# A change to a kernel

A Trainium2 kernel in raw Bass. Each change is traced through the code before it is run; then its result is given, and at the end why.

## The inputs

From the reference program:

~~~python
D_MODEL = 1024
BATCH = 1
SEQ = 256
DEPTH = 2
CTX_LEN = 256
GRID_W = 64
N_MIXERS = 2
EXPAND = 2
D_INNER = EXPAND * D_MODEL
MLSTM_HEADS = 4
MLSTM_HEAD_DIM = D_INNER // MLSTM_HEADS
CHUNK = 64
CONV_K = 3
FOURIER_GROUPS = 8
FOURIER_GROUP_DIM = D_INNER // FOURIER_GROUPS
N_MLSTM_LAYERS = (DEPTH + 1) // 2
N_FOURIER_LAYERS = DEPTH // 2
LAST_MLSTM = ((DEPTH - 1) // N_MIXERS) * N_MIXERS
EPS = 1e-6
H = MLSTM_HEADS
DH = MLSTM_HEAD_DIM
N_EVEN = (DEPTH + 1) // 2
N_ODD = DEPTH // 2
D_A = D_MODEL // 2
A_CONV = 3
D_B = D_MODEL // 2
POOL_WINDOWS = (2, 4, 8, 16)
POOL_GROUPS = len(POOL_WINDOWS)
POOL_GC = D_B // POOL_GROUPS
EV_IN = 3 * D_A + D_B
EV_MIX = D_A + D_B
D_C = D_MODEL // 2
HEAD_DIM = 64
H_C = D_C // HEAD_DIM
Q_BLOCK = 128
D_D = D_MODEL // 2
D_CONV = 31
OD_IN = 3 * D_C + H_C + 2 * D_D
OD_MIX = D_C + D_D
D_FF = int(math.ceil((8 * D_MODEL / 3) / 256) * 256)
ALPHA = (2.0 * DEPTH) ** 0.25
BETA = (8.0 * DEPTH) ** -0.25
LN_EPS = 1e-5
def setup_inputs(seed=0):
    out = dict(first_inputs(seed))
    for name, value in second_inputs(seed + 1).items():
        if name != "x":
            out[name + "_2"] = value
    return out
def setup_inputs(seed=0):
    import zlib
    import numpy as np
    out = dict(_drawn_inputs(seed))
    spreads = {}
    factors = {'m_conv_b': 2.893,
     'm_b_i': 21.848,
     'od_forget_b_2': 39.488,
     'od_dw_b_2': 8.0,
     'od_cn_g_2': 6.015,
     'od_cn_b_2': 21.749}
    for name, (base, spread) in spreads.items():
        noise = np.random.default_rng([zlib.crc32(name.encode()), seed]).standard_normal(out[name].shape)
        drawn = base * np.exp(spread * noise) if base else spread * noise
        out[name] = __import__('jax').numpy.asarray(drawn.astype(out[name].dtype))
    for name, factor in factors.items():
        out[name] = (out[name] * factor).astype(out[name].dtype)
    return out
~~~

## The kernel

This version passes the check below. Parts that the changes do not touch are left out, as marked.

~~~python
from contextlib import ExitStack
import numpy as np
import concourse.bass as bass
from concourse import mybir
F32 = mybir.dt.float32
F32R = mybir.dt.float32r
ALU = mybir.AluOpType
ACT = mybir.ActivationFunctionType
AX = mybir.AxisListType
P = 128
D = 1024
KD = D // P
SEQ = 256
# ... lines 14 to 17 left out
HEADS = 4
DH = E // HEADS
# ... lines 20 to 24 left out
FF = 2816
KF = FF // P
HALF = 512
KH = HALF // P
# ... lines 29 to 35 stand in the diff
LN_EPS = 1e-5
NEG = -1e30
RING = 2
DFT_H = GD // 2 + 1
DFT_C = 2 * DFT_H
UNROLL = 4
SLOT = 2048
# ... lines 43 to 46 left out
STARTS = {}
_at = 0
for _name, _n in (("xm", N_XM), ("qk", N_QK), ("oz", N_OZ), ("mout", N_MOUT),
                  ("fin", N_FIN), ("fout", N_FOUT), ("evin", N_EVIN), ("evout", N_EVOUT),
                  ("ffi0", N_FFI), ("ffo0", N_FFO), ("odin", N_ODIN), ("odout", N_ODOUT),
                  ("ffi1", N_FFI), ("ffo1", N_FFO)):
    STARTS[_name] = _at
# ... lines 54 to 56 left out
ODIN_BLOCKS = (0, 1, 2, 3, 4, 6, 5, 7, 8, 9)
# ... lines 58 to 93 left out
def since(kind, name):
    total = 0
    for other, (n, centred, split, keep) in NORMS.items():
        if other == name:
            return total
        total += {"mean": centred, "centred": centred * n, "var": 1, "root": 1, "hi": split * n,
                  "split": split * n, "out": keep * n}.get(kind, n)
class Chain:
    def __init__(self, eng, sem):
        self.eng, self.sem, self.base, self.n = eng, sem, 0, 0
    def step(self, ins):
        ins.then_inc(self.sem, 1)
        self.n += 1
    def join(self, back=0):
        self.eng.wait_ge(self.sem, self.base + self.n - back)
    def enter(self, i, per):
        self.start, self.per = self.n, per
        self.base, self.n = i * per + self.start, 0
    def leave(self, rounds):
        assert self.n == self.per, (self.n, self.per)
        self.base, self.n = 0, self.start + rounds * self.per
def program(nc, w_in, x_in, ctx_in, vec_in, vec2_in, cst_in, dft_in, fsel_in, row_in, out):
    with ExitStack() as ctx:
        sems = {}
        def S(name):
            if name not in sems:
                sems[name] = ctx.enter_context(nc.semaphore(name))
            return sems[name]
        def tensors(stack):
            return lambda name, shape, dtype=F32: stack.enter_context(nc.sbuf_tensor(name, list(shape), dtype))
# ... lines 124 to 135 left out
        ones_h = sb("ones_h", (P, P))
# ... lines 137 to 195 left out
        fourier = ExitStack()
        dft_room = tensors(fourier)("dft_parts", (P, 4 * (DFT_C + 3 * SEQ)), F32R)
        fourier.close()
# ... lines 199 to 201 left out
        g_hi = sc("g_hi", (P, KF, SEQ), F32R)
        g_lo = sc("g_lo", (P, KF, SEQ), F32R)
        sq = sc("sq", (P, KD, SEQ))
        gate = sc("gate", (P, 2, SEQ))
        gated = sc("gated", (P, 4, SEQ))
        vec2 = sc("vec2", (P, VECS2))
        pad_a = sc("pad_a", (P, KH, 32 + SEQ))
        third = ExitStack()
        st = tensors(third)
        dft = st("dft", (P, 2, DFT_C + 3 * SEQ))
        pq = [st(f"pq_{part}", (P, 2, 2, DFT_C), F32R) for part in ("hi", "lo")]
        zf = st("zf", (P, KE, SEQ))
        third.close()
        third = ExitStack()
        st = tensors(third)
        pad_b = st("pad_b", (P, KH, 32 + SEQ))
        pad_c = st("pad_c", (P, KH, 32 + SEQ))
        pad_d = st("pad_d", (P, KH, 32 + SEQ))
# ... lines 220 to 225 stand in the diff
        frow = sc("frow", (FH, 5, SEQ))
        fsel = sc("fsel", (FH, FH, P))
        stat = sc("stat", (P, 3, 2 * FH))
        second.close()
        ps = ctx.enter_context(nc.psum_tensor("ps", [P, 8, 512], F32))
        def vcol(name, k=0, n=1):
            if name in VEC:
                return vec[:, bass.ds(VEC[name][0] + k, n)]
            return vec2[:, bass.ds(VEC2[name][0] + k, n)]
# ... lines 235 to 237 left out
        ident = cc("ident")
        gate_w = vcol("gate_w", 0, 48 * 16).rearrange("p (c g) -> p c g", g=16)
        forget_w = vcol("forget_w", 0, KD * FH).rearrange("p (k f) -> p k f", f=FH)
# ... lines 241 to 247 left out
        conv_mean, conv_var = ps[:, 2, 0:SEQ], ps[:, 3, 0:SEQ]
# ... lines 249 to 258 left out
        def _(sp):
            def load(q):
                if q >= RING:
                    sp.wait_ge(S("lo_ready"), 2 * (q - RING) + 2)
                sp.dma_start(ring[:, q % RING, :], w_in[block_of(q)]).then_inc(loaded[q % RING], 16)
            def load_ada(a):
# ... lines 265 to 269 left out
                at = a if a < N_ADA0 else a + STARTS["mout"]
                sp.dma_start(ada_home(n), w_in[at]).then_inc(ada_loaded[n], 16)
# ... lines 272 to 285 left out
            def load_rest(a, z):
                with sp.Fori(a // RING, z // RING) as i:
                    for s in range(RING):
                        sp.wait_ge(S("lo_ready"), i * (2 * RING) + 2 * (s - RING) + 2)
# ... lines 290 to 299 left out
            for half in range(2):
                k = slice(half * KD // 2, (half + 1) * KD // 2)
                sp.wait_ge(S("norm_out"), since("out", "ffn1") + (half + 1) * KD // 2)
# ... lines 303 to 305 left out
        def _(pe):
            mm = nc.tensor.matmul
            def slot(q0, body, t, u, i=0):
                for half in range(2):
                    pe.wait_ge(S("lo_ready"), i * (2 * UNROLL) + (2 * (q0 + u) + half + 1))
                    body(t, u % 4, (q0 + u) % 2, half)\
                        .then_inc(S("slot_done") if half else S("half_used"), 1)
            def walk(n, q0, body):
                for t in range(min(n, UNROLL)):
                    slot(q0, body, t, t)
                at = UNROLL
                if n // UNROLL > 2:
# ... lines 318 to 320 left out
                    at = n // UNROLL * UNROLL
# ... lines 322 to 328 left out
            def project(n, name, x, moved, norm=None, before=0, last_slot=None):
                def body(t, u, s, half):
# ... lines 331 to 334 left out
                    for k in range(4 * half, 4 * half + 4):
                        if norm is not None and isinstance(t, int) and t == 0:
                            pe.wait_ge(S("norm_split"), since("split", norm) + k + 1)
# ... lines 338 to 356 left out
            def column_sum(dst, weight, src, n, ready, done, before=0):
                for k in range(n):
                    if ready is not None:
                        pe.wait_ge(ready, before + k + 1)
                    last = mm(dst, weight, src(k), start=(k == 0), stop=(k == n - 1))
                last.then_inc(done, 1)
            pe.wait_ge(S("silc_ready"), 1)
            def ada_rows(a):
# ... lines 365 to 367 left out
                late = a >= N_ADA0
                at, count = (a - N_ADA0, N_ADA1) if late else (a, N_ADA0)
# ... lines 370 to 376 left out
            def ada_turn(late):
                if not late:
                    pe.wait_ge(S("fold_ready"), 1)
                pe.wait_ge(S("ada_moved"), late + 1)
# ... lines 381 to 393 left out
            def xm_slot(t):
                u = t % 2
                for half in range(2):
                    pe.wait_ge(S("lo_ready"), 2 * (STARTS["xm"] + t) + half + 1)
# ... lines 398 to 413 left out
            for hd in range(HEADS):
                for part in range(2):
                    for half in range(2):
                        pe.wait_ge(S("lo_ready"), 2 * (STARTS["qk"] + 2 * hd + part) + half + 1)
# ... lines 418 to 462 left out
            pe.wait_ge(S("v_moved"), 4 * HEADS)
# ... lines 464 to 466 left out
            def oz_half(t, half):
                if half == 0 and t >= 2:
                    pe.wait_ge(S("oz_moved"), t - 1)
                pe.wait_ge(S("lo_ready"), 2 * (STARTS["oz"] + t) + half + 1)
# ... lines 471 to 476 left out
            def mout_half(t, half):
                c = 2 * t + half
                if t == 0 and half == 0:
                    pe.wait_ge(S("oz_moved"), N_OZ)
                    pe.wait_ge(S("heads_moved"), HEADS - 1)
                pe.wait_ge(S("lo_ready"), 2 * (STARTS["mout"] + t) + half + 1)
# ... lines 483 to 495 left out
            def columns():
                pe.wait_ge(S("g_ready"), 1)
                pe.wait_ge(S("scores_moved"), HEADS)
# ... lines 499 to 504 left out
            def spread(hd):
                if hd:
                    pe.wait_ge(S("diag_ready"), hd)
# ... lines 508 to 512 left out
                mm(ps[:, 1, :], sel, room[:, 6:8, :], start=True, stop=True).then_inc(S("spread_done"), 1)
# ... lines 514 to 546 left out
            for n in range(HEADS):
                at = 11 + 6 * n
# ... lines 549 to 595 left out
            accumulate(N_FOUT, "fout", (g_hi, g_lo), lambda c, t: pe.wait_ge(S("fy_split"), c // 2 + 1))
# ... lines 597 to 604 left out
            accumulate(N_EVOUT, "evout", (g_hi, g_lo), lambda c, t: pe.wait_ge(S("evmix_split"), max(c + 1, KH)))
# ... lines 606 to 612 left out
            def forget():
                pe.wait_ge(S("norm_out"), since("out", "ffn0") + KD)
# ... lines 615 to 618 left out
            def odd_in(t, u, s, half):
                if half == 0 and t >= 2:
                    pe.wait_ge(S("odin_moved"), t - 1)
# ... lines 622 to 625 left out
                for k in range(4 * half, 4 * half + 4):
                    if t == 0:
                        pe.wait_ge(S("norm_split"), since("split", "ffn0") + k + 1)
# ... lines 629 to 632 left out
                            w, x = [a[:, k, b * P:(b + 1) * P] for a in (x_hi, x_lo)], \
                                [a[:, s, k, :] for a in wide_tiles]
                        last = triple(ps[:, t % 2, b * SEQ:(b + 1) * SEQ], w, x, k == 0 and b == 0, k == KD - 1)
                return last
# ... lines 637 to 642 stand in the diff
                    mm(ps[:, bank, at:at + n], U[:, hd, t * P:(t + 1) * P], U[:, FH + hd, 0:n],
                       start=True, stop=False, skip_group_check=True)
                    last = mm(ps[:, bank, at + n - P:at + n], ident, cc("mask_b"), start=False, stop=True,
                              skip_group_check=True)
                last.then_inc(S("logits_done"), 1)
            def turn(hd):
                pe.wait_ge(S("prob_ready"), hd + 1)
                if hd >= 2:
                    pe.wait_ge(S("probT_moved"), hd - 1)
                b = 2 + hd % 2
                nc.tensor.transpose(ps[:, b, 0:P], logit[:, hd, 0, 0:P], ident)
                nc.tensor.transpose(ps[:, b, P:2 * P], logit[:, hd, 1, 0:P], ident)
                nc.tensor.transpose(ps[:, b, 3 * P:4 * P], logit[:, hd, 1, P:2 * P], ident)\
                    .then_inc(S("probT_done"), 1)
            def attend(hd):
                pe.wait_ge(S("probT_moved"), hd + 1)
                b, c = hd % 2, hd // 2
                if hd % 2 == 0:
# ... lines 661 to 675 stand in the diff
                    pe.wait_ge(S("odin_moved"), 6)
                if t == 8:
                    pe.wait_ge(S("odin_moved"), 8)
                for hd in ((0, 1, 2), (3,), (4, 5, 6), (7,))[t - 6] if t >= 6 else ():
# ... lines 680 to 686 left out
            def mixed_slot(t):
                def body(t, u, s, half):
                    c = (KH + 2 * t + half) % (2 * KH)
                    if t == 0 and half == 1:
# ... lines 691 to 699 stand in the diff
                        pe.wait_ge(S("conv_split"), c + 1)
                    for m in range(KD):
                        last = triple(acc[:, m, :], [w[:, s, half, m * P:(m + 1) * P] for w in deep_tiles],
                                      [a[:, c, :] for a in (g_hi, g_lo)],
                                      t == 0 and half == 0 and m % 2 == 0, half == 1)
                        if t == N_ODOUT - 1 and half == 1 and m in (1, 3, 5):
                            last.then_inc(S("bank_summed"), 1)
                    return last
                slot(STARTS["odout"], body, t, t)
            pe.wait_ge(S("exp_ready"), FH)
# ... lines 710 to 718 stand in the diff
            feed_forward(1)
        @block.scalar
        def _(act):
            do = nc.scalar.activation
            chain = Chain(act, S("act_order"))
            def hi(q, i=0, per=0):
                if isinstance(q, int) and q >= SLOTS:
                    return
                act.wait_ge(loaded[q % RING], i * (16 * per // RING) + (q // RING + 1) * 16)
                for half in range(2):
                    if q >= 2:
                        act.wait_ge(S("slot_done" if half else "half_used"), i * per + (q - 1))
                    part = slice(half * SLOT // 2, (half + 1) * SLOT // 2)
                    do(w_hi[:, q % 2, part], ring[:, q % RING, part], ACT.Copy).then_inc(S("hi_ready"), 1)
# ... lines 733 to 735 left out
            def units(n, name, body=None):
# ... lines 737 to 745 left out
                at = UNROLL
                if n // UNROLL > 2:
# ... lines 748 to 750 left out
                    at = (n // UNROLL - 1) * UNROLL
# ... lines 752 to 761 left out
            def move_rows(late):
                act.wait_ge(S("ada_done"), N_ADA0 + N_ADA1 * late)
                if late:
                    act.wait_ge(S("ada_turned"), 1)
                do(arow[:, :], ps[:, 5 + late, 0:SEQ], ACT.Copy).then_inc(S("ada_moved"), 1)
# ... lines 767 to 773 left out
            do(rstd[:, :], ps[:, 7, :], ACT.Sqrt, bias=eps[:, 0:1]).then_inc(S("root_0"), 1)
# ... lines 775 to 777 left out
            for k in range(KD):
                if k == 4:
                    hi(STARTS["xm"] + 1)
                for t, col, dst in ((0, 1, hc), (1, 0, hl)):
                    act.wait_ge(S("rooted_0"), 2 * t + k // 4 + 1)
                    do(dst[:, 0, k, :], V[:, k, t * CTX:t * CTX + SEQ], ACT.Identity,
                       bias=modl[:, k, col:col + 1], scale=scl[:, t * KD + k:t * KD + k + 1])\
# ... lines 785 to 802 left out
            def round_head(hd):
# ... lines 804 to 807 left out
                for k in range(HC):
                    act.wait_ge(S("xconv_ready"), HC * hd + k + 1)
                    do(xsplit[:, 0, k, :], xconv[:, HC * hd + k, :], ACT.Copy).then_inc(S("xc_rounded"), 1)
# ... lines 811 to 829 left out
            for hd in range(HEADS):
                for r in range(12):
# ... lines 832 to 844 left out
                    else:
# ... lines 846 to 848 left out
                        do(V[:, HC * hd + r - 8, :], ps[:, r % 4, :], ACT.Copy).then_inc(S("v_moved"), 1)
                if hd < HEADS - 1:
                    round_head(hd + 1)
            def softplus_of_minus(x, t, ready, done):
# ... lines 853 to 857 left out
                do(t, t, ACT.Ln, bias=1.0).then_inc(done, 1)
# ... lines 859 to 872 left out
            def weigh(hd):
# ... lines 874 to 881 left out
                act.wait_ge(S("diag_ready"), hd + 1)
                for d, t, lo, hi in ((0, 0, 0, SEQ), (0, 1, 0, SEQ), (0, 2, P, SEQ),
                                     (1, 0, 0, SEQ), (1, 1, 0, SEQ), (1, 3, 0, P)):
                    chain.step(do(w[:, d, t, lo:hi], ps[:, 0, d * SEQ + lo:d * SEQ + hi], ACT.Exp,
                                  bias=gcol[:, d, t, hd:hd + 1]))
# ... lines 887 to 891 left out
            def move_values(hd):
# ... lines 893 to 895 left out
                at = 4 if hd < HEADS - 1 else 0
# ... lines 897 to 909 left out
            def round_y(hd):
                act.wait_ge(S("head_scaled"), hd + 1)
                do(y_hi[:, HC * hd:HC * hd + HC, :], work(2 * (hd % 2)), ACT.Copy).then_inc(S("y_rounded"), 1)
# ... lines 913 to 915 left out
            do(grow(3)[:, 0], grow(3)[:, 0], ACT.Exp, scale=-1.0).then_inc(S("floor_ready"), 1)
# ... lines 917 to 936 left out
            def norm(name, bias, n=KD, src=X, centred=True, split=True, keep=True):
                for k in range(n):
                    kind = "centred" if centred else "in"
                    act.wait_ge(S(f"norm_{kind}"), since(kind, name) + k + 1)
                    do(sq[:, k, :], src[:, k, :], ACT.Square).then_inc(S("norm_squares"), 1)
                act.wait_ge(S("norm_var"), since("var", name) + 1)
                e = 1 if centred else 0
                do(rstd[:, 0:SEQ], var_ps, ACT.Sqrt, bias=eps[:, e:e + 1]).then_inc(S("norm_root"), 1)
                def shift(dst, k, done):
                    act.wait_ge(S("norm_scaled"), since("scaled", name) + k + 1)
                    if bias is None:
                        do(dst[:, k, :], sq[:, k, :], ACT.Copy).then_inc(done, 1)
                    else:
                        do(dst[:, k, :], sq[:, k, :], ACT.Identity, bias=bias(k)).then_inc(done, 1)
# ... lines 951 to 956 left out
            act.wait_ge(S("y_ready"), HEADS)
# ... lines 958 to 970 left out
            for t in range(N_FIN):
                hi(STARTS["fin"] + t + 2)
                move_fin(t, t % 4)
                if t == 9:
                    act.wait_ge(S("dft_ready"), 16)
                    do(dft_parts[0], dft[:, :, :], ACT.Copy).then_inc(S("dft_rounded"), 1)
            for g in range(GROUPS):
                if g >= 2:
                    act.wait_ge(S("f_done"), g - 1)
                for n in range(2):
                    act.wait_ge(S("pq_done"), 2 * g + n + 1)
                    do(pq[0][:, g % 2, n, :], ps[:, 2 * (g % 2) + n, 0:DFT_C], ACT.Copy).then_inc(S("pq_rounded"), 1)
# ... lines 983 to 985 left out
            def move_evin(t, u):
                act.wait_ge(S("slot_done"), STARTS["evin"] + t + 1)
                if t < 2:
                    dst = pad_a[:, 2 * t:2 * t + 2, 32:]
                else:
                    dst = U[:, 2 * (t - 2):2 * (t - 2) + 2, :]
                do(dst, ps[:, u, :].rearrange("p (b j) -> p b j", b=2), ACT.Copy)\
# ... lines 993 to 995 left out
            norm("mix0", lambda k: vcol("mix_b0", k))
            def feed_forward(l):
# ... lines 998 to 1000 left out
                        act.wait_ge(S("ffi_moved"), t + (N_FFI * l - 1))
                    do(gate[:, u % 2, :], ps[:, u, 0:SEQ], ACT.Silu).then_inc(S("gate_ready"), 1)
                units(N_FFI, f"ffi{l}", gating)
# ... lines 1004 to 1009 stand in the diff
                    if t >= 2:
                        act.wait_ge(S("odin_moved"), t - 1)
                    do(gate[:, t % 2, :], ps[:, t % 2, SEQ:2 * SEQ], ACT.Sigmoid).then_inc(S("glu_ready"), 1)
                    return
                if t == 4:
                    act.wait_ge(S("odin_moved"), 4)
                    act.wait_ge(S("pads_set"), 3)
                src = ps[:, t % 2, :].rearrange("p (b j) -> p b j", b=2)
                if t < 8:
                    at = 4 * ODIN_BLOCKS[t] - 16
                    chain.step(do(U[0:FD, at:at + 4:2, :], src[0:FD], ACT.Copy))
                    last = do(U[FD:P, at + 1:at + 4:2, :], src[FD:P], ACT.Copy)
                else:
                    last = do(vtok[:, :, (t - 8) * SEQ:(t - 7) * SEQ], src, ACT.Copy)
                last.then_inc(S("odin_moved"), 1)
            def exponentials(hd):
                act.wait_ge(S("max_ready"), hd + 1)
                for t in range(2):
                    n = P * (t + 1)
                    last = do(logit[:, hd, t, 0:n], ps[:, 4 + hd % 4, t * SEQ:t * SEQ + n], ACT.Exp, scale=FD ** -0.5,
                              bias=stat[:, 1, 2 * hd + t:2 * hd + t + 1],
                              accum_out=stat[:, 2, 2 * hd + t:2 * hd + t + 1])
                    if t == 0:
                        chain.step(last)
                last.then_inc(S("exp_ready"), 1)
            def weighed(hd):
                act.wait_ge(S("sum_ready"), hd + 1)
                for t in range(2):
                    a = logit[:, hd, t, 0:P * (t + 1)]
                    last = do(a, a, ACT.Copy, scale=stat[:, 2, 2 * hd + t:2 * hd + t + 1])
                    if t == 0:
                        chain.step(last)
                last.then_inc(S("prob_ready"), 1)
            def move_turned(hd):
                act.wait_ge(S("probT_done"), hd + 1)
                if hd >= 2:
                    act.wait_ge(S("attn_done"), hd - 1)
                chain.step(do(probT[:, hd % 2, 0, :], ps[:, 2 + hd % 2, 0:SEQ], ACT.Copy))
                do(probT[:, hd % 2, 1, P:SEQ], ps[:, 2 + hd % 2, 3 * P:4 * P], ACT.Copy)\
# ... lines 1049 to 1062 stand in the diff
                        act.dma_start(U[row:row + 1, FH + b:2 * FH:2, :], frow[b:FH:2, 3, :])\
                            .then_inc(S("cum_placed"), 16)
                if t == 6:
                    for hd in range(3):
                        exponentials(hd)
                if t == 7:
# ... lines 1069 to 1082 stand in the diff
            round_attention(0)
            move_turned(3)
            weighed(6)
            move_odin(9)
            exponentials(7)
            move_turned(4)
            weighed(7)
            move_turned(5)
            round_attention(1)
            hi(STARTS["odout"] + 1)
            load_root()
# ... lines 1094 to 1110 stand in the diff
            norm("mix1", lambda k: vcol("mix_b1", k))
            feed_forward(1)
        @block.gpsimd
        def _(pool):
            pair_op = nc.gpsimd.tensor_tensor
            def lo(q):
                for half in range(2):
                    pool.wait_ge(S("hi_ready"), 2 * q + half + 1)
                    part = slice(half * SLOT // 2, (half + 1) * SLOT // 2)
                    pair_op(w_lo[:, q % 2, part], ring[:, q % RING, part], w_hi[:, q % 2, part],
                        ALU.subtract).then_inc(S("lo_ready"), 1)
            lo(STARTS["xm"])
# ... lines 1123 to 1126 left out
            pool.wait_ge(S("scores_done"), HEADS)
# ... lines 1128 to 1131 left out
            for g in range(GROUPS):
                pool.wait_ge(S("fy_rounded"), g + 1)
                c = slice(2 * g, 2 * g + 2)
                pair_op(g_lo[:, c, :], zf[:, c, :], g_hi[:, c, :], ALU.subtract).then_inc(S("fy_split"), 1)
            pool.wait_ge(S("norm_in"), since("in", "rmsf") + KD)
            for a in (pad_a, pad_b, pad_c, pad_d):
                nc.gpsimd.memset(a[:, :, 0:32], 0.0).then_inc(S("pads_clear"), 1)
            for c in range(2 * KH):
                pool.wait_ge(S("evmix_rounded"), c + 1)
                src = U[:, 3 * KH + c if c < KH else c - KH, :]
                pair_op(g_lo[:, c, :], src, g_hi[:, c, :], ALU.subtract).then_inc(S("evmix_split"), 1)
            def feed_forward(l):
                def rest(t, u):
                    pool.wait_ge(S("ffi_rounded"), t + (N_FFI * l + 1))
                    pair_op(g_lo[:, t, :], gated[:, u, :], g_hi[:, t, :], ALU.subtract).then_inc(S("ffi_split"), 1)
# ... lines 1147 to 1153 left out
            pool.wait_ge(S("norm_in"), since("in", "mix0") + KD)
            nc.gpsimd.memset(U[:, 0:2 * FH, :], 0.0).then_inc(S("pads_set"), 1)
            for b in range(2):
                row = FD * (1 - b)
                pool.wait_ge(S("pads_set"), b + 1)
# ... lines 1159 to 1180 stand in the diff
            v = nc.vector
            chain = Chain(dve, S("dve_order"))
            def lo(q, i=0, per=0, halves=(0, 1)):
                if isinstance(q, int) and q >= SLOTS:
                    return
                for half in halves:
                    dve.wait_ge(S("hi_ready"), i * (2 * per) + (2 * q + half + 1))
                    part = slice(half * SLOT // 2, (half + 1) * SLOT // 2)
                    v.tensor_tensor(w_lo[:, q % 2, part], ring[:, q % RING, part], w_hi[:, q % 2, part],
                                    ALU.subtract).then_inc(S("lo_ready"), 1)
            def units(n, name, body=None):
                q0 = STARTS[name]
                for t in range(min(n, UNROLL)):
                    lo(q0 + t + 2, halves=() if body is None and t == n - 1 else (0, 1))
                    if body is not None:
                        body(t, t)
                at = UNROLL
                if n // UNROLL > 2:
# ... lines 1199 to 1203 left out
                    at = (n // UNROLL - 1) * UNROLL
# ... lines 1205 to 1212 left out
            v.memset(ones_h[:, :], 1.0 / HALF).then_inc(S("ones_ready"), 1)
# ... lines 1214 to 1219 left out
            v.tensor_tensor(fold[:, :], fold[:, :], ident[:, 96:128], ALU.add).then_inc(S("fold_ready"), 1)
# ... lines 1221 to 1247 left out
            v.scalar_tensor_tensor(scl[:, KD:2 * KD], modl[:, KD:2 * KD, 0], 1.0, vcol("norm_g0", 0, KD),
                                   ALU.add, ALU.mult).then_inc(S("mod0_ready"), 1)
# ... lines 1250 to 1253 left out
            for n in range(2 * KD + 1):
# ... lines 1255 to 1260 left out
                if n:
# ... lines 1262 to 1264 left out
                    v.tensor_tensor(dst[:, 1, k, :], xconv[:, k, t * CTX:t * CTX + SEQ], dst[:, 0, k, :],
                                    ALU.subtract).then_inc(S("h_ready"), 1)
# ... lines 1267 to 1292 left out
            def split_head(hd):
                for k in range(HC):
                    dve.wait_ge(S("xc_rounded"), HC * hd + k + 1)
                    v.tensor_tensor(xsplit[:, 1, k, :], xconv[:, HC * hd + k, :], xsplit[:, 0, k, :],
                                    ALU.subtract).then_inc(S("xc_split"), 1)
# ... lines 1298 to 1312 left out
            v.scalar_tensor_tensor(scl[:, 2 * KD:3 * KD], modl[:, 4 * KD:5 * KD, 0], 1.0,
                                   vcol("norm_g1", 0, KD), ALU.add, ALU.mult).then_inc(S("mod1_ready"), 1)
            dve.wait_ge(S("lo_ready"), 2 * (STARTS["qk"] + 2))
            for hd in range(HEADS):
                for r in range(2 * HC):
                    dve.wait_ge(S("qk_rounded"), 2 * HC * hd + r + 1)
                    v.scalar_tensor_tensor(qk_lo[:, r, :], ps[:, r % 4, :], 1.0 if r < 4 else DH ** -0.5,
                                           qk_hi[:, r, :], ALU.mult, ALU.subtract).then_inc(S("qk_split"), 1)
                    if r == 3:
                        dve.wait_ge(S("gate_rounded"), hd + 1)
                        parts = gate_parts[:, hd % 2].rearrange("p (a e) g -> p a e g", a=2)
                        v.tensor_tensor(parts[:, :, :, 16:32],
                                        gate_w[:, 0:2 * KE, :].rearrange("p (a h e) g -> p h a e g", a=2,
                                                                         h=HEADS)[:, hd],
                                        parts[:, :, :, 0:16], ALU.subtract).then_inc(S("gate_split"), 1)
# ... lines 1328 to 1331 left out
                else:
                    dve.wait_ge(S("gates_done"), HEADS)
# ... lines 1334 to 1340 left out
            for g, a in ((0, 0), (2, 1), (1, 2), (3, 3)):
                ins = v.tensor_scalar(grow(a)[:, 0], ps[0:HEADS, g, :].rearrange("p (t j) -> p t j", t=2),
# ... lines 1343 to 1345 left out
            ins.then_inc(S("grow_moved"), 1)
# ... lines 1347 to 1363 left out
            v.tensor_tensor(rows2(0), rows2(0), rows2(6), ALU.subtract).then_inc(S("g_ready"), 1)
# ... lines 1365 to 1377 left out
            def mask_diagonals(hd):
# ... lines 1379 to 1381 left out
                for n, (d, t, lo) in enumerate(((0, 2, 0), (0, 3, P), (1, 2, 0), (1, 3, P))):
                    ins = v.scalar_tensor_tensor(wexp[hd % 2][:, d, t, lo:lo + P], ps[:, 0, d * SEQ + lo:d * SEQ + lo + P],
# ... lines 1384 to 1466 left out
            def norm(name, gain, centred, n=KD, src=X, bias=None, split=True, late=None):
                dst = sq if src is X else src
                if centred:
                    dve.wait_ge(S("norm_mean"), since("mean", name) + 1)
# ... lines 1471 to 1475 left out
                if centred:
                    dve.wait_ge(S("norm_centred"), since("centred", name) + n)
                dve.wait_ge(S("norm_root"), since("root", name) + 1)
                chain.step(v.reciprocal(rstd[:, 0:SEQ], rstd[:, 0:SEQ]))
                chain.join()
                for k in range(n + split):
# ... lines 1482 to 1484 left out
                    if split and k >= 1:
                        k -= 1
                        dve.wait_ge(S("norm_hi"), since("hi", name) + k + 1)
# ... lines 1488 to 1490 left out
            def residual(name, stage, index, term):
                for m in range(KD):
# ... lines 1493 to 1497 left out
                    term(m).then_inc(S("norm_in"), 1)
                lo(STARTS[after[stage]] + 1, halves=(0,))
                dve.wait_ge(S("norm_in"), since("in", name) + KD)
# ... lines 1501 to 1509 left out
            norm("rms1", lambda k: scl[:, 2 * KD + k:2 * KD + k + 1], False,
                 bias=lambda k: modl[:, 3 * KD + k, 0:1], late=STARTS["fin"] + 1)
            for t in range(N_FIN):
                lo(STARTS["fin"] + t + 2)
                if t < 8:
                    dve.wait_ge(S("u_rounded"), t + 1)
                    v.tensor_tensor(g_lo[:, 2 * t:2 * t + 2, :], ps[:, t % 4, :].rearrange("p (b j) -> p b j", b=2),
                                    g_hi[:, 2 * t:2 * t + 2, :], ALU.subtract).then_inc(S("fin_moved"), 1)
# ... lines 1518 to 1522 left out
            def rest_of_pq(g):
                for n in range(2):
                    dve.wait_ge(S("pq_rounded"), 2 * g + n + 1)
                    v.tensor_tensor(pq[1][:, g % 2, n, :], ps[:, 2 * (g % 2) + n, 0:DFT_C], pq[0][:, g % 2, n, :],
                                    ALU.subtract).then_inc(S("pq_moved"), 1)
            rest_of_pq(0)
            for g in range(GROUPS):
# ... lines 1530 to 1536 left out
                v.tensor_copy(g_hi[:, 2 * g:2 * g + 2, :], a).then_inc(S("fy_rounded"), 1)
# ... lines 1538 to 1565 left out
            def taps():
                chain.join()
                for t in range(KH):
                    chain.step(v.tensor_scalar(U[:, t, :], pad_d[:, t, 30:30 + SEQ], vcol("ev_conv", 3 * t), None,
                                               ALU.mult))
                for k in (1, 2):
                    for t in range(KH):
                        chain.join(KH - 1)
                        chain.step(v.scalar_tensor_tensor(U[:, t, :], pad_d[:, t, 30 + k:30 + k + SEQ],
                                                          vcol("ev_conv", 3 * t + k), U[:, t, :],
                                                          ALU.mult, ALU.add))
            def pool_out():
                dve.wait_ge(S("pool_done"), 1)
                for g in range(KH):
# ... lines 1580 to 1583 left out
                    v.tensor_copy(g_hi[:, g, :], U[:, 3 * KH + g, :]).then_inc(S("evmix_rounded"), 1)
# ... lines 1585 to 1609 left out
            for t in range(KH):
                chain.join(KH - 1 - t)
                v.tensor_copy(g_hi[:, KH + t, :], U[:, t, :]).then_inc(S("evmix_rounded"), 1)
            units(N_EVOUT, "evout")
            residual("mix0", "evout", 2, scaled_term)
            norm("mix0", lambda k: vcol("mix_g0", k), True, bias=lambda k: vcol("mix_b0", k),
                 late=STARTS["ffi0"] + 1)
            def feed_forward(l):
                def gating(t, u):
# ... lines 1619 to 1624 left out
                    v.tensor_copy(g_hi[:, t, :], gated[:, u, :]).then_inc(S("ffi_rounded"), 1)
# ... lines 1626 to 1628 left out
                norm(f"ffn{l}", lambda k: vcol(f"ffn_g{l}", k), True, bias=lambda k: vcol(f"ffn_b{l}", k),
                     split=l == 0, late=STARTS[after[f"ffo{l}"]] + 1)
            feed_forward(0)
            chain.step(v.memset(frow[:, 4, :], 1.0))
            def gated_unit(t):
                dve.wait_ge(S("glu_ready"), t + 1)
                v.tensor_tensor(pad_a[:, t, 32:], gate[:, t % 2, :], ps[:, t % 2, 0:SEQ], ALU.mult)\
                    .then_inc(S("odin_moved"), 1)
            def taps(k, pair):
                for t in pair:
                    chain.join(1)
                    chain.step(v.scalar_tensor_tensor(acc31[:, t, :], pad_a[:, t, bass.ds(k + 2, SEQ)],
                                                      vcol("dw_w", k * KH + t), acc31[:, t, :],
                                                      ALU.mult, ALU.add))
            def convolved(k0, k1):
                for k in range(k0, k1):
# ... lines 1645 to 1650 stand in the diff
                                           vcol("dw_b", t), ALU.mult, ALU.add))
            def final_tap(t):
                v.scalar_tensor_tensor(acc31[:, t, :], pad_a[:, t, TAPS + 1:TAPS + 1 + SEQ],
                                       vcol("dw_w", (TAPS - 1) * KH + t), acc31[:, t, :],
# ... lines 1655 to 1667 stand in the diff
                    chain.step(v.tensor_reduce(stat[:, 0, 2 * hd + t:2 * hd + t + 1],
                                               ps[:, 4 + hd % 4, t * SEQ:t * SEQ + P * (t + 1)], AX.X, ALU.max))
                chain.join()
                v.tensor_scalar(stat[:, 1, 2 * hd:2 * hd + 2], stat[:, 0, 2 * hd:2 * hd + 2], -FD ** -0.5, None,
                                ALU.mult).then_inc(S("max_ready"), 1)
            def sum_inverse(hd):
                dve.wait_ge(S("exp_ready"), hd + 1)
                r = stat[:, 2, 2 * hd:2 * hd + 2]
                v.reciprocal(r, r).then_inc(S("sum_ready"), 1)
            for t in (0, 1):
                lo(STARTS["odin"] + 2 + t)
                gated_unit(t)
                first_tap(t)
            convolved(1, 3)
            lo(STARTS["odin"] + 4)
            gated_unit(2)
            first_tap(2)
            convolved(3, 5)
            lo(STARTS["odin"] + 5)
            gated_unit(3)
# ... lines 1688 to 1696 stand in the diff
            chain.join()
            chain.step(v.tensor_tensor_scan(frow[:, 2, :], frow[:, 4, :], frow[:, 0, :], 0.0,
                                            ALU.mult, ALU.add))
# ... lines 1700 to 1757 stand in the diff
            dve.wait_ge(S("norm_centred"), since("centred", "conv") + KH)
            for k in range(KH):
                v.scalar_tensor_tensor(acc31[:, k, :], acc31[:, k, :], vcol("cn_g", k), rstd[:, 0:SEQ],
                                       ALU.mult, ALU.mult).then_inc(S("norm_scaled"), 1)
            for k in range(KH + 1):
                if k < KH:
                    dve.wait_ge(S("conv_whole"), k + 1)
                    v.tensor_copy(g_hi[:, k, :], sq[:, k, :]).then_inc(S("conv_hi"), 1)
                if k:
# ... lines 1767 to 1773 stand in the diff
                 late=STARTS["ffi1"] + 1)
            feed_forward(1)
def _columns(a):
# ... lines 1777 to 1865 left out
~~~

## The check

Each version is built for the chip and then run in the instruction-level simulator with its race detector on. The run must end, and the outputs must be finite and agree with the reference within bounds. A version can fail by a data race, a semaphore race, a deadlock, NaN or inf, wrong values, a read of memory that it has not written, or a refusal by the build. The simulator fills memory that was never written with NaN and refuses most reads of bytes that still belong to an earlier tile. The race detector takes semaphore waits and drains, with what follows from them, as order. Queue order serves between TensorE's matmuls and transposes, except in the row-tile case below; on another engine it does not order a compute instruction's write after an earlier compute instruction's read, whatever the distance. It also counts as data races, when nothing orders them, two engines on one PSUM bank and 32-partition quadrant, reads included; two matmuls from different row tiles of one tiling mode into one bank and quadrant; and two Pool instructions in which different Q7 cores both read or both write the same 16 partitions, the cores being counted from each operand's start partition. A wait on an engine's compute instruction covers its earlier compute instructions. Most reads of SBUF or PSUM bytes last written under another tensor's name are refused, padding included.

## Change 1, to the kernel above

~~~diff
--- before.py
+++ after.py
@@ -29,7 +29,7 @@
 FH = 8
 FD = 64
 TAPS = 31
-POOL_TAPS = 24
+PE_TAPS = 24
 WINDOWS = (2, 4, 8, 16)
 ALPHA = 4.0 ** 0.25
 RMS_EPS = 1e-6
@@ -220,6 +220,9 @@
         h2 = st("h2", (P, KH, SEQ))
         third.close()
         acc31 = sc("acc31", (P, KH, SEQ))
+        diag_stack = ExitStack()
+        diag = tensors(diag_stack)("diag", (P, PE_TAPS, P))
+        diag_stack.close()
         logit = sc("logit", (P, FH, 2, SEQ))
         probT = sc("probT", (P, 2, 2, SEQ))
         vtok = sc("vtok", (P, 2, HALF))
@@ -637,6 +640,8 @@
             def logits(hd):
                 if hd >= 4:
                     pe.wait_ge(S("exp_ready"), hd - 3)
+                elif hd == 3:
+                    pe.wait_ge(S("taps_moved"), 1)
                 bank = 4 + hd % 4
                 for t in range(2):
                     n, at = P * (t + 1), t * SEQ
@@ -661,15 +666,22 @@
                     pe.wait_ge(S("odin_moved"), 9 + c % 2)
                     if c >= 2:
                         pe.wait_ge(S("attn_split"), c - 1)
-                at = SEQ * b
-                mm(ps[:, c % 2, at:at + SEQ], vtok[:, 0, c * P:(c + 1) * P], probT[:, b, 0, :],
+                part, own = slice(FD * b, FD * (b + 1)), slice(FD * hd, FD * (hd + 1))
+                mm(ps[part, c % 2, 0:SEQ], vtok[:, 0, own], probT[:, b, 0, :],
                    start=True, stop=False, skip_group_check=True)
-                mm(ps[:, c % 2, at + P:at + SEQ], vtok[:, 1, c * P:(c + 1) * P], probT[:, b, 1, P:SEQ],
+                mm(ps[part, c % 2, P:SEQ], vtok[:, 1, own], probT[:, b, 1, P:SEQ],
                    start=False, stop=True, skip_group_check=True).then_inc(S("attn_done"), 1)
             for t in range(N_ODIN):
                 if t == 3:
                     forget()
                 slot(STARTS["odin"], odd_in, t, t)
+                if t == 4:
+                    pe.wait_ge(S("diagonals"), 1)
+                    pe.wait_ge(S("odin_moved"), KH)
+                    for k in range(PE_TAPS):
+                        last = mm(ps[:, 7, 0:SEQ], diag[:, k, :], pad_a[:, KH - 1, k + 2:k + 2 + SEQ],
+                                  start=(k == 0), stop=(k == PE_TAPS - 1))
+                    last.then_inc(S("taps_summed"), 1)
                 if t == 6:
                     pe.wait_ge(S("cum_placed"), 32)
                     pe.wait_ge(S("pads_set"), 3)
@@ -691,9 +703,6 @@
                         for hd in range(4, 6):
                             attend(hd)
                             turn(hd + 2)
-                        pe.wait_ge(S("probT_moved"), 7)
-                        column_sum(conv_mean, ones_h[:, :], lambda k: acc31[:, k, :], KH, S("norm_in"),
-                                   S("norm_mean"), since("in", "conv"))
                     if c >= KH:
                         pe.wait_ge(S("attn_split"), c - KH + 1)
                     else:
@@ -710,9 +719,11 @@
             mixed_slot(0)
             for hd in range(6, FH):
                 attend(hd)
+            mixed_slot(1)
+            column_sum(conv_mean, ones_h[:, :], lambda k: acc31[:, k, :], KH, S("norm_in"),
+                       S("norm_mean"), since("in", "conv"))
             column_sum(conv_var, ones_h[:, :], lambda k: sq[:, k, :], KH, S("norm_squares"),
                        S("norm_var"), since("squares", "conv"))
-            mixed_slot(1)
             mixed_slot(2)
             mixed_slot(3)
             norm("mix1", True)
@@ -1004,6 +1015,9 @@
                 units(N_FFO, f"ffo{l}")
                 norm(f"ffn{l}", lambda k: vcol(f"ffn_b{l}", k), split=l == 0)
             feed_forward(0)
+            for k in range(PE_TAPS):
+                last = do(diag[:, k, :], ident, ACT.Copy, scale=vcol("dw_w", k * KH + KH - 1))
+            last.then_inc(S("diagonals"), 1)
             def move_odin(t):
                 act.wait_ge(S("slot_done"), STARTS["odin"] + t + 1)
                 if t < 4:
@@ -1049,14 +1063,16 @@
                     .then_inc(S("probT_moved"), 1)
             def round_attention(c):
                 act.wait_ge(S("attn_done"), 2 * c + 2)
-                chain.step(do(g_hi[0:FD, KH + c, :], ps[0:FD, c % 2, 0:SEQ], ACT.Copy))
-                do(g_hi[FD:P, KH + c, :], ps[FD:P, c % 2, SEQ:2 * SEQ], ACT.Copy).then_inc(S("attn_rounded"), 1)
+                do(g_hi[:, KH + c, :], ps[:, c % 2, 0:SEQ], ACT.Copy).then_inc(S("attn_rounded"), 1)
             for t in range(8):
                 hi(STARTS["odin"] + t + 2)
                 move_odin(t)
                 if t == 3:
                     softplus_of_minus(frow[:, 0, :], frow[:, 1, :], S("forget_moved"), S("forget_log"))
                 if t == 5:
+                    act.wait_ge(S("taps_summed"), 1)
+                    do(acc31[:, KH - 1, :], ps[:, 7, 0:SEQ], ACT.Identity, bias=vcol("dw_b", KH - 1))\
+                        .then_inc(S("taps_moved"), 1)
                     act.wait_ge(S("cum_ready"), 1)
                     for b in range(2):
                         row = FD * (1 - b)
@@ -1069,14 +1085,13 @@
                     for hd in range(3):
                         weighed(hd)
                     exponentials(3)
+            weighed(3)
             hi(STARTS["odout"])
             move_odin(8)
-            exponentials(4)
-            weighed(3)
-            exponentials(5)
             for hd in range(2):
                 move_turned(hd)
-            exponentials(6)
+            for hd in range(4, 7):
+                exponentials(hd)
             for hd in (4, 5):
                 weighed(hd)
             move_turned(2)
@@ -1094,17 +1109,17 @@
             for hd in range(6, FH):
                 move_turned(hd)
             round_attention(2)
+            round_attention(3)
+            hi(STARTS["odout"] + 2)
             for k in range(KH):
                 act.wait_ge(S("norm_centred"), since("centred", "conv") + k + 1)
                 do(sq[:, k, :], acc31[:, k, :], ACT.Square).then_inc(S("norm_squares"), 1)
-            hi(STARTS["odout"] + 2)
-            round_attention(3)
+            hi(STARTS["odout"] + 3)
             act.wait_ge(S("norm_var"), since("var", "conv") + 1)
             do(rstd[:, 0:SEQ], conv_var, ACT.Sqrt, bias=eps[:, 1:2]).then_inc(S("norm_root"), 1)
             for k in range(KH):
                 act.wait_ge(S("norm_scaled"), since("scaled", "conv") + k + 1)
                 do(sq[:, k, :], acc31[:, k, :], ACT.Silu, bias=vcol("cn_b", k)).then_inc(S("conv_whole"), 1)
-            hi(STARTS["odout"] + 3)
             hi(STARTS["odout"] + 4)
             load_root()
             hi(STARTS["odout"] + 5)
@@ -1159,22 +1174,6 @@
                 nc.gpsimd.memset(U[row:row + 1, b:FH:2, :], 1.0).then_inc(S("pads_set"), 1)
             pool.wait_ge(S("pads_set"), 3)
             feed_forward(0)
-            chain = Chain(pool, S("pool_order"))
-            conv3, last_pad = acc31[:, KH - 1, :], pad_a[:, KH - 1, :]
-            pool.wait_ge(S("odin_moved"), KH)
-            chain.step(nc.gpsimd.tensor_scalar(conv3, last_pad[:, 2:2 + SEQ], vcol("dw_w", KH - 1),
-                                               vcol("dw_b", KH - 1), ALU.mult, ALU.add))
-            for k in range(1, POOL_TAPS):
-                product = gated[:, k % 2, :]
-                if k >= 3:
-                    chain.join(1)
-                chain.step(nc.gpsimd.tensor_scalar(product, last_pad[:, k + 2:k + 2 + SEQ],
-                                                   vcol("dw_w", k * KH + KH - 1), None, ALU.mult))
-                chain.join()
-                chain.step(pair_op(conv3, conv3, product, ALU.add))
-            for q in range(STARTS["odout"] + 2, STARTS["odout"] + 4):
-                pool.wait_ge(S("lo_ready"), 2 * q)
-                lo(q)
             feed_forward(1)
         @block.vector
         def _(dve):
@@ -1645,6 +1644,10 @@
                     taps(k, (0, 1))
                     if k >= 3:
                         taps(k - 2, (2,))
+                    if k == 20:
+                        dve.wait_ge(S("taps_moved"), 1)
+                    if 20 <= k < TAPS - 5:
+                        taps(k + 4, (3,))
             def first_tap(t):
                 dve.wait_ge(S("odin_moved"), t + 1)
                 chain.step(v.tensor_scalar(acc31[:, t, :], pad_a[:, t, 2:2 + SEQ], vcol("dw_w", t),
@@ -1655,13 +1658,8 @@
                                        ALU.mult, ALU.add).then_inc(S("norm_in"), 1)
             def split_attention(c):
                 dve.wait_ge(S("attn_rounded"), c + 1)
-                for b in range(2):
-                    part = slice(FD * b, FD * (b + 1))
-                    ins = v.tensor_tensor(g_lo[part, KH + c, :], ps[part, c % 2, SEQ * b:SEQ * (b + 1)],
-                                          g_hi[part, KH + c, :], ALU.subtract)
-                    if b == 0:
-                        chain.step(ins)
-                ins.then_inc(S("attn_split"), 1)
+                v.tensor_tensor(g_lo[:, KH + c, :], ps[:, c % 2, 0:SEQ], g_hi[:, KH + c, :], ALU.subtract)\
+                    .then_inc(S("attn_split"), 1)
             def maximum(hd):
                 dve.wait_ge(S("logits_done"), hd + 1)
                 for t in range(2):
@@ -1688,9 +1686,8 @@
             dve.wait_ge(S("forget_done"), 1)
             v.tensor_scalar(frow[:, 0, :], ps[0:FH, 4, 0:SEQ], rows[0:FH, 4:5], None, ALU.add)\
                 .then_inc(S("forget_moved"), 1)
-            convolved(5, 8)
+            convolved(5, 7)
             lo(STARTS["odin"] + 6)
-            convolved(8, 10)
             dve.wait_ge(S("forget_log"), 1)
             chain.step(v.scalar_tensor_tensor(frow[:, 0, :], frow[:, 0, :], 0.0, frow[:, 1, :],
                                               ALU.min, ALU.subtract))
@@ -1700,58 +1697,56 @@
             chain.join()
             v.tensor_scalar(frow[:, 3, :], frow[:, 2, :], -float(FD) ** 0.5, None, ALU.mult)\
                 .then_inc(S("cum_ready"), 1)
-            convolved(10, 11)
+            convolved(7, 10)
             lo(STARTS["odin"] + 7)
-            convolved(11, 14)
+            convolved(10, 13)
             lo(STARTS["odin"] + 8)
-            convolved(14, 16)
+            convolved(13, 15)
             for hd in range(3):
                 maximum(hd)
             lo(STARTS["odin"] + 9)
             for hd in range(3):
                 sum_inverse(hd)
-            convolved(16, 18)
+            convolved(15, 17)
             maximum(3)
-            convolved(18, 19)
-            lo(STARTS["odout"])
-            convolved(19, 20)
+            convolved(17, 18)
             maximum(4)
             sum_inverse(3)
             maximum(5)
             maximum(6)
-            convolved(20, 21)
+            lo(STARTS["odout"])
             sum_inverse(4)
             sum_inverse(5)
-            convolved(21, 22)
+            convolved(18, 19)
             sum_inverse(6)
-            convolved(22, 24)
+            convolved(19, 22)
             split_attention(0)
+            convolved(22, 23)
+            maximum(7)
+            convolved(23, 24)
+            sum_inverse(7)
             convolved(24, 25)
-            maximum(7)
-            convolved(25, 26)
-            sum_inverse(7)
-            convolved(26, 28)
             split_attention(1)
-            convolved(28, TAPS - 1)
-            dve.wait_ge(S("pool_order"), 2 * POOL_TAPS - 1)
-            late = range(POOL_TAPS, TAPS - 1)
-            for k in late:
-                if k > late[2]:
-                    chain.join()
-                taps(k, (3,))
-                if k in late[:2]:
-                    taps(TAPS - 3 + k - POOL_TAPS, (2,))
-                if k - POOL_TAPS in (2, 3, 4):
-                    final_tap(k - POOL_TAPS - 2)
+            lo(STARTS["odout"] + 1)
+            convolved(25, 27)
+            for c in range(2, KH):
+                split_attention(c)
+            convolved(27, TAPS - 1)
+            final_tap(0)
             chain.join()
+            taps(TAPS - 3, (2,))
+            final_tap(1)
+            chain.join()
+            taps(TAPS - 2, (2,))
+            chain.join()
+            final_tap(2)
             final_tap(3)
-            lo(STARTS["odout"] + 1)
+            lo(STARTS["odout"] + 2)
             dve.wait_ge(S("norm_mean"), since("mean", "conv") + 1)
             for k in range(KH):
                 v.tensor_tensor(acc31[:, k, :], acc31[:, k, :], conv_mean, ALU.subtract)\
                     .then_inc(S("norm_centred"), 1)
-            for c in range(2, KH):
-                split_attention(c)
+            lo(STARTS["odout"] + 3)
             dve.wait_ge(S("norm_root"), since("root", "conv") + 1)
             chain.step(v.reciprocal(rstd[:, 0:SEQ], rstd[:, 0:SEQ]))
             chain.join()
@@ -1767,7 +1762,6 @@
                     dve.wait_ge(S("conv_hi"), k)
                     v.tensor_tensor(g_lo[:, k - 1, :], sq[:, k - 1, :], g_hi[:, k - 1, :], ALU.subtract)\
                         .then_inc(S("conv_split"), 1)
-            dve.wait_ge(S("lo_ready"), 2 * STARTS["ffi1"])
             lo(STARTS["ffi1"])
             residual("mix1", "odout", 4, scaled_term)
             norm("mix1", lambda k: vcol("mix_g1", k), True, bias=lambda k: vcol("mix_b1", k),
~~~

### Trace

1. Hunks in order.
 - `POOL_TAPS` becomes `PE_TAPS`, still 24.
 - `diag` (P, 24, 128) is allocated and released just before `logit`.
 - `logits(3)` gains a wait on `taps_moved`.
 - `attend` writes 64 partitions, columns 0:256, of bank `c % 2`.
 - PE adds 24 matmuls into bank 7 after odin slot 4.
 - `column_sum` for conv_mean (bank 2) moves from mixed slot 0 to after `mixed_slot(1)`.
 - ACT builds `diag`; rounds attention in one op; moves bank 7 to `acc31[:, 3]` at t == 5; reorders `weighed(3)`, `exponentials(4..6)`, `round_attention(3)` and `hi(odout+2)`, `hi(odout+3)`.
 - Pool loses its taps and two `lo`.
 - DVE's taps 24..29 of tile 3 move into `convolved`; it gets one-op `split_attention`, all odout `lo`, a new schedule; loses the waits on `pool_order` and `lo_ready`.

2. Memory of `diag`. It takes 24·128·4 = 12288 bytes; `logit` takes 8·2·256·4 = 16384 from the same start, so `diag` lies wholly inside `logit` and space does not grow. Is a byte read under the wrong name? PE reads `diag` after `diagonals` ≥ 1, set on the last of 24 ACT writes. ACT first writes `logit` in `exponentials(0)` at t == 6, after `taps_summed` at t == 5, so the PE reads are over. Later reads of `logit` (`weighed`: 0:128 and 0:256; `turn`: the same columns) cover only what `exponentials` wrote. Under `diag` earlier lay `zf`, `dft`, `pq`, or `pad_b..d` and `h2`; their use precedes mix0, and ACT's ffn0 norm has waited on DVE's `norm_scaled`. The aliasing is ordered.

3. Operands of the matmuls. `diag[:, k, :]` is ident times the per-partition `dw_w` column k·4+3, a diagonal, so transposing changes nothing. `pad_a[:, 3, k+2:k+258]` ends at 281 of 288 for k = 23. `odin_moved` ≥ 4: can ACT supply some of the four in place of a gated unit? `move_odin(4)` waits for 4 itself, so the first four come from `gated_unit(0..3)`. Columns 0:32 were cleared by Pool under the same name, long before. The `vec2` load wait is not printed; ACT follows DVE's ffn0 work by semaphores.

4. Bank 7. Earlier work there would belong to ffn0, whose norm PE already awaited through `norm_split`. PE writes it at t == 4, ACT reads it after `taps_summed`, and `logits(3)`, the next writer, waits for `taps_moved`. `logits(7)` waits for `exp_ready` 4. No two engines meet there.

5. Tap coverage of tile 3. PE does k = 0..23, ACT adds `dw_b`, and `if 20 <= k < TAPS - 5` gives `taps(k + 4)` = 24..29 for k = 20..25; `final_tap(3)` does 30. The `convolved` ranges 1-3, 3-5, 5-7, 7-10, 10-13, 13-15, 15-17, 17-18, 18-19, 19-22, 22-23, 23-24, 24-25, 25-27, 27-30 have no gap. The wait on `taps_moved` is at k = 20, first trip of tile 3. Tile 2 gets 1..27 in the loop, then 28 and 29 by hand, then 30.

6. DVE read-after-write with `chain.join(1)`. In trip k = 20 the steps are tiles 0, 1, 2, 3; tile 0 of trip 21 leaves out only tile 3's step. With three per trip, only tile 2's. At the end, trip 29 issues 0, 1, 2; tile 2's join(1) covers tile 0's step, so `final_tap(0)` is ordered. The `chain.join()` next covers tile 1 before `final_tap(1)` and tile 2's tap 27 before tap 28. A join precedes tap 29, another precedes `final_tap(2)`. Tile 3's tap 29 was in trip 25. All closed.

7. `attend`. For hd = 5: c = 2, b = 1, output partitions 64:128, `own` = 320:384, equal to the old c·128+64. The K range stays 128 partitions, so there is one row tile; the column tile starts at 0 or 64, both legal in the Trainium skill's TensorE page. Does `start=True` of the odd head destroy the even head? The PSUM page states that it clears bits of the bank only in the quadrants written, here 2 and 3; the even head owns 0 and 1. The second matmul, columns 128:256, accumulates on set bits. `round_attention` waits `attn_done` 2c+2, both heads; `split_attention` reads the bank after `attn_rounded`. `attend(4)` waits `attn_split` 1, `attend(6)` waits 2. Values match the old halves.

8. Deadlock, ACT up to t == 7. PE taps need `gated_unit(3)`, which follows `lo(odin+5)`; that needs `hi(odin+5)` at t = 3, needing slot odin+3. No dependence on slot 5. At t = 5 ACT waits `taps_summed`, issued before slot 5, then `cum_ready`, which DVE reaches after `lo(odin+6)` and `forget_log` from t = 3. DVE waits for `taps_moved` only at k = 20, far later.

9. ACT after t == 7. `weighed(3)` now precedes `move_odin(8)` and needs `sum_ready` 4; DVE first does `maximum(4)`, which needs `logits(4)`. That needs slot 8 (`odin_moved` 7, `lo(odin+8)`), `odin_moved` 8 from `move_odin(7)`, and `exp_ready` 1: all earlier. `sum_inverse(3)` needs `exponentials(3)`, done. Next DVE `maximum(5)`, `maximum(6)`, then `lo(odout)` needs `hi(odout)`, which follows `weighed(3)` and slot odin+8. `move_turned(0)` and `(1)` need turns whose place (lines 680 to 686) is left out; their printed needs, `prob_ready` 1 and 2, are met, as is `exp_ready` 4 for `logits(7)`. `exponentials(4..6)` need maxima already issued ahead of `lo(odout)`. `sum_inverse(4..6)` follow.

10. The tail. `split_attention(0)` needs `round_attention(0)`, which precedes `exponentials(7)`; `maximum(7)` comes after it on DVE, `sum_inverse(7)` before `weighed(7)`. `split_attention(1)` serves mixed slot 0's second half; `lo(odout+1)` follows `hi(odout+1)`. `round_attention(2)` needs attends 4 and 5, inside slot 0; `round_attention(3)` needs attends 6 and 7, after it. `mixed_slot(1)` needs `attn_split` 4, issued by DVE before `convolved(27, ...)`. The column sum then needs the final taps, which need nothing more of PE. `hi(odout+2)` waits slot 0 and `hi(odout+3)` slot 1; `lo(odout+2)` and `lo(odout+3)` follow in DVE order. Slots 2 and 3 use `conv_split`. No cycle.

11. Removed waits. `probT_moved` 7 protected bank 2 for conv_mean; now `attend(6)` and `attend(7)` wait 7 and 8 before it, which also frees bank 3. The `lo_ready` wait ordered Pool's increments before DVE's; DVE now makes them all. Pool's next work waits `ffi_rounded`, so its `g_lo` writes follow the odout reads. In-place centring of `acc31` waits `norm_mean`; Squares wait `norm_centred`; scaling waits `norm_root`.

12. Weighing. No fault was found in the printed lines. The riskiest new access is `diag` inside `logit`'s bytes, closed by ACT's `act.wait_ge(S("taps_summed"), 1)`; second is bank 7, closed by the `taps_moved` wait in `logits(3)`. The remaining doubt is the unseen lines of turns and the 64-partition output. Forecast: it passes.

Verdict before the run: it passes the check (chance of passing: 85 in 100).

### Result

The version passed the check. It also gave the right result on a Trainium2 chip.

## Why change 1 passed

A near version failed with a data race:

~~~text
RaceCondition: Single-core race (core 0)
READ(diag) without proper synchronization with prior op WRITE(acc31) which is DVE instruction #888, but this READ is only synchronized with DVE instructions through #886.
[cut]
~~~

From that version to this one:

~~~diff
--- before.py
+++ after.py
@@ -214,7 +214,4 @@
         third.close()
         third = ExitStack()
-        diag = tensors(third)("diag", (P, PE_TAPS, P))
-        third.close()
-        third = ExitStack()
         st = tensors(third)
         pad_b = st("pad_b", (P, KH, 32 + SEQ))
@@ -224,4 +221,7 @@
         third.close()
         acc31 = sc("acc31", (P, KH, SEQ))
+        diag_stack = ExitStack()
+        diag = tensors(diag_stack)("diag", (P, PE_TAPS, P))
+        diag_stack.close()
         logit = sc("logit", (P, FH, 2, SEQ))
         probT = sc("probT", (P, 2, 2, SEQ))
@@ -641,4 +641,6 @@
                 if hd >= 4:
                     pe.wait_ge(S("exp_ready"), hd - 3)
+                elif hd == 3:
+                    pe.wait_ge(S("taps_moved"), 1)
                 bank = 4 + hd % 4
                 for t in range(2):
@@ -675,5 +677,5 @@
                 slot(STARTS["odin"], odd_in, t, t)
                 if t == 4:
-                    pe.wait_ge(S("diag_ready"), HEADS + 1)
+                    pe.wait_ge(S("diagonals"), 1)
                     pe.wait_ge(S("odin_moved"), KH)
                     for k in range(PE_TAPS):
@@ -1016,5 +1018,5 @@
             for k in range(PE_TAPS):
                 last = do(diag[:, k, :], ident, ACT.Copy, scale=vcol("dw_w", k * KH + KH - 1))
-            last.then_inc(S("diag_ready"), 1)
+            last.then_inc(S("diagonals"), 1)
             def move_odin(t):
                 act.wait_ge(S("slot_done"), STARTS["odin"] + t + 1)
@@ -1731,9 +1733,10 @@
                 split_attention(c)
             convolved(27, TAPS - 1)
-            taps(TAPS - 3, (2,))
             final_tap(0)
             chain.join()
+            taps(TAPS - 3, (2,))
+            final_tap(1)
+            chain.join()
             taps(TAPS - 2, (2,))
-            final_tap(1)
             chain.join()
             final_tap(2)
~~~

The change could most easily have broken in the placement of `diag`, whose 12288 bytes per partition borrow another tensor's room. `diag` is opened after `acc31`, which stays live, and closed before `logit`, so it occupies `logit`'s first 12288 of 16384 bytes. The first `logit` write, `exponentials(0)` at t == 6, comes after `act.wait_ge(S("taps_summed"), 1)` at t == 5, so PE's `diag` reads are complete.

In the near version `diag` was opened and closed inside `third`, and `acc31` was then allocated from the same start. Its 4·256·4 = 4096 bytes were the first 4096 bytes of `diag`. PE waits for `odin_moved` 4, which covers DVE only through `gated_unit(3)`; that is likely #886. DVE then runs on into `convolved(5, 7)`, which writes `acc31`; #888 is likely its first tap. No wait of PE covers that write. Earlier `first_tap` writes to the same bytes would also have spoiled the diagonals (not run on its own).

The deciding rule comes from the code and the message: between two compute engines, tensors sharing bytes need waits or drains, or what follows from them, ordering one's reads against the other's writes. Moving the allocation removes the overlap.

The trace in hindsight. The forecast was right. Step 2 decided it: `diag` "lies wholly inside `logit`", and 24·128·4 = 12288 against 16384 recounts correctly. That placement is also what keeps it off `acc31`, which the step does not name. One detail of step 2 is false, without effect on the forecast: `zf` did not lie under `diag`. With Fourier groups of 256, `dft` and the two `pq` take 8208 + 2·4128 = 16464 bytes from the start that `acc31` shares, and `diag` ends at 4096 + 12288 = 16384. Step 9 rested on left-out lines for where the turns are issued, step 4 partly for earlier use of bank 7, and step 3 for the load of `vec2`. The pass and the right result on the chip settle these doubts for this version, as well as the 64-partition outputs of step 7.

To carry over. When a scratch tensor is released so later tensors reuse its bytes, list each tensor allocated afterwards from that start and check that its first write to those bytes after the scratch is written waits for the scratch's last read.
